# A change to a kernel

A Trainium2 kernel in Tile. Each change is traced through the code before it is run; then its result is given, and at the end why.

## The inputs

From the reference program:

~~~python
D_MODEL = 1024
BATCH = 1
SEQ = 1024
DEPTH = 1
DEC_BATCH = 1
DEC_SEQ = 32
PAST_LEN = 2048
CHUNK = 64
QBLK = 128
PE_DIM = 256
DA_HEADS = 4
DA_HD = 64
DA_VD = 2 * DA_HD
RT_HEADS = 4
RT_KD = 128
RT_VD = 128
D_FF = 2816
CONV_W = 3
N_BUCKETS = 32
MAX_DIST = 128
EPS = 1e-6
ROPE_BASE = 10000.0
DA_Q = DA_HEADS * 2 * DA_HD
DA_K = DA_HEADS * 2 * DA_HD
DA_V = DA_HEADS * DA_VD
RT_Q = RT_HEADS * RT_KD
RT_K = RT_HEADS * RT_KD
RT_V = RT_HEADS * RT_VD
RT_G = RT_HEADS * RT_VD
IN_WIDTHS = (DA_Q, DA_K, DA_V, RT_Q, RT_K, RT_V, RT_G, D_MODEL, D_MODEL)
D_IN = DA_Q + DA_K + DA_V + RT_Q + RT_K + RT_V + RT_G + 2 * D_MODEL
kernel_name = "diffattn_retention_parallel_streaming_encoder"
_first_inputs = setup_inputs
_narrow_inputs = setup_inputs
~~~

The reference program's inputs, by name, type and shape:

~~~text
x_prompt: float32 [1, 1024, 1024]
x_sample: float32 [1, 32, 1024]
p_prompt: float32 [1, 1, 1024, 256]
p_sample: float32 [1, 1, 32, 256]
cache_k: float32 [1, 1, 2048, 4, 128]
cache_v: float32 [1, 1, 2048, 4, 128]
state_ret: float32 [1, 1, 4, 128, 128]
state_conv: float32 [1, 1, 2, 2816]
rel_bias: float32 [32, 4]
g_mix: float32 [1, 1024]
w_in: float32 [1, 1024, 5632]
g_q: float32 [1, 64]
g_k: float32 [1, 64]
lam_q1: float32 [1, 64]
lam_k1: float32 [1, 64]
lam_q2: float32 [1, 64]
lam_k2: float32 [1, 64]
g_da: float32 [1, 128]
g_rt: float32 [1, 128]
w_bd: float32 [1, 512, 1024]
w_br: float32 [1, 512, 1024]
w_o: float32 [1, 1024, 1024]
g_ffn: float32 [1, 1024]
w_g: float32 [1, 1024, 2816]
w_u: float32 [1, 1024, 2816]
conv_w: float32 [1, 3, 2816]
conv_b: float32 [1, 2816]
w_d: float32 [1, 2816, 1024]
g_pe: float32 [1, 1024]
w_pe: float32 [1, 256, 1024]
w_pg: float32 [1, 1024, 1024]
~~~

## The kernel

This version passes the check below. Parts that the changes do not touch are left out, as marked.

~~~python
from contextlib import ExitStack
import numpy as np
import concourse.bass as bass
import concourse.tile as tile
from concourse import mybir
from concourse._compat import with_exitstack
F32 = mybir.dt.float32
F32R = mybir.dt.float32r
I32 = mybir.dt.int32
AF = mybir.ActivationFunctionType
ALU = mybir.AluOpType
AX = mybir.AxisListType
SEQ, DEC, D, PAST, FF, PED = 1024, 32, 1024, 2048, 2816, 256
T = SEQ + DEC
H = 4
KD = D // 128
NT = SEQ // 128
NF = FF // 128
NKT = PAST // 128
HT = T // 2
SC = HT // 2
CW = 352
CHUNKS = [(i * CW, CW) for i in range(T // CW)]
EPS = 1e-6
LAM0 = 0.2
MAGIC = 1597463007.0
C_RM, C_F, C_V, C_MASK, C_J, C_JS = 0, 512, 576, 590, 846, 974
C_ID = C_JS + 64
NC_CONST = C_ID + 128
def _gamma(h):
    return 1.0 - 2.0 ** (-5.0 - h)
def _constants():
    c = np.zeros((128, NC_CONST), np.float64)
    i = np.arange(128)
    j = np.arange(256)
    c[:, C_MASK:C_MASK + 256] = np.where((i[:, None] < 64) & (j[None, :] >= 192), -1e30, 0.0)
    c[127 - i, C_J + i] = 1.0
    c[i, C_ID + i] = 1.0
    for m in range(2):
        q = np.arange(32)
        c[127 - q, C_JS + m * 32 + q] = 1.0
    scale = 128.0 ** -0.5
    for h in range(H):
        g = _gamma(h)
        c[:, C_RM + h * 128:C_RM + (h + 1) * 128] = np.where(
            i[None, :] >= i[:, None], g ** (-(i[:, None] + 1.0)) * scale, 0.0)
        c[:, C_V + h] = g ** (i + 1.0)
# ... lines 48 to 60 left out
    large = 8 + (np.log(nf / np.float32(8)) / np.float32(np.log(16.0)) * np.float32(8)).astype(np.int32)
    bucket = np.where(rel > 0, 16, 0) + np.where(n < 8, n, np.minimum(large, 15))
    hot = np.zeros((32, 384), np.float32)
    hot[bucket, np.arange(383)] += 1.0
    hot[15, :383] -= 1.0
    return c.astype(np.float32), rot.astype(np.float32), hot
@with_exitstack
def layer_kernel(ctx: ExitStack, tc: tile.TileContext, I, O):
    nc = tc.nc
    V, S, PE, G = nc.vector, nc.scalar, nc.tensor, nc.gpsimd
    def pool(name, bufs=1, stack=ctx, **kw):
        return stack.enter_context(tc.tile_pool(name=name, bufs=bufs, **kw))
    dram = pool("scratch", space=bass.MemoryType.DRAM)
    const = pool("const")
    wp = pool("wp")
    mp = pool("mp")
    sp = pool("sp")
    ap_ = pool("act")
    pg = pool("pg", bufs=3, space=bass.MemoryType.PSUM)
    ps_ = pool("ps", bufs=3, space=bass.MemoryType.PSUM)
    pm = pool("pm", bufs=2, space=bass.MemoryType.PSUM)
    d_xT = dram.tile([KD * 128, T], F32, name="d_xT")
    d_od = dram.tile([H * 128, T], F32, name="d_od")
    d_or = dram.tile([H * 128, T], F32, name="d_or")
    d_gt = dram.tile([2 * KD * 128, T], F32, name="d_gt")
    d_h = dram.tile([KD * 128, T], F32, name="d_h")
    d_pp = dram.tile([KD * 128, T], F32, name="d_pp")
    d_s = dram.tile([NF * 128, T], F32, name="d_s")
    d_vs = dram.tile([DEC, H * 128], F32, name="d_vs")
    d_b = dram.tile([H, 384], F32, name="d_b")
    def load(out, in_):
        nc.sync.dma_start(out=out, in_=in_)
    def store(out, in_):
        G.dma_start(out=out, in_=in_)
    def gt(n=512):
        return pg.tile([128, 512], F32, name="gt", tag="g")[:, :n]
    def st(n=512):
        return ps_.tile([128, 512], F32, name="st", tag="s")[:, :n]
    def mt(n=512):
        return pm.tile([128, 512], F32, name="mt", tag="m")[:, :n]
    def mtile(n=512, dt=F32):
        return mp.tile([128, n], dt, name="mtile", tag="M", bufs=3)
    def etile():
        return mp.tile([128, CW], F32, name="etile", tag="E", bufs=3)
    def small(n, name="sm", bufs=6):
        return sp.tile([128, n], F32, name=name, tag=f"{name}{n}", bufs=bufs)
    def copy(out, in_):
        return S.activation(out, in_, AF.Copy)
    def after(ins, other):
        tc.add_manual_dep(ins.ins, other.ins.name,
                          mybir.DependencyInfo(mybir.DependencyClass.NoSync, mybir.DependencyReason.DATA),
                          reason="order")
        return ins
    def rsqrt_steps(y, ss, n, scale, eps=EPS):
        v = small(n, "rsv", 2)
        t = small(n, "rst", 2)
        V.tensor_scalar(out=v, in0=ss, scalar1=scale, scalar2=eps, op0=ALU.mult, op1=ALU.add)
        yield
        V.tensor_scalar(out=y.bitcast(I32), in0=v.bitcast(I32), scalar1=-0.5, scalar2=MAGIC,
                        op0=ALU.mult, op1=ALU.add)
        yield
        for _ in range(3):
# ... lines 123 to 127 left out
            yield
    def rsqrt(y, ss, n, scale, eps=EPS):
        for _ in rsqrt_steps(y, ss, n, scale, eps):
            pass
    ident = const.tile([128, 128], F32, name="ident")
# ... lines 133 to 135 left out
    ones = const.tile([128, 1], F32, name="ones")
    V.memset(ones, 1.0)
    convw = const.tile([128, 110], F32, name="convw")
    cvec = const.tile([128, 49], F32, name="cvec")
    convb = cvec[:, 0:22]
    gffn, gpe = cvec[:, 30:38], cvec[:, 38:46]
    gmix = const.tile([128, 8], F32, name="gmix")
    gda = const.tile([128, 3], F32, name="gda")
# ... lines 144 to 147 left out
    def vectors():
# ... lines 149 to 151 left out
        S.dma_start(out=vraw[0:22, 128:256], in_=I["conv_b"].rearrange("o (f p) -> (o f) p", p=128))
        for n, nm in enumerate(("g_mix", "g_ffn", "g_pe")):
            S.dma_start(out=vraw[22 + 8 * n:30 + 8 * n, 128:256], in_=I[nm].rearrange("o (f p) -> (o f) p", p=128))
        S.dma_start(out=vraw[46:47, 128:256], in_=I["g_da"])
        S.dma_start(out=vraw[47:48, 128:256], in_=I["g_rt"])
# ... lines 157 to 163 left out
        V.tensor_scalar(out=gda[:, 0:1], in0=cvec[:, 46:47], scalar1=1.0 - LAM0, scalar2=None, op0=ALU.mult)
        V.tensor_scalar(out=gda[:, 1:2], in0=cvec[:, 47:48], scalar1=0.5, scalar2=None, op0=ALU.mult)
        V.tensor_scalar(out=gda[:, 2:3], in0=cvec[:, 48:49], scalar1=0.125, scalar2=None, op0=ALU.mult)
    def load_w(pieces, width=1024):
        raw = wp.tile([128, 1024], F32, name="wraw", tag="raw", bufs=2)
        for o, w, src in pieces:
            if len(src.shape) == 3:
                k = src.shape[1]
                load(raw[:, 0:width].rearrange("p (k c) -> p k c", k=k)[:, :, o:o + w], src)
            else:
                load(raw[:, o:o + w], src)
        return raw
    def split_w(pieces, width=1024):
        raw = pieces if not isinstance(pieces, list) else load_w(pieces, width)
        parts = []
        for c in range(0, width, 512):
            hi = wp.tile([128, 512], F32R, name="whi", tag="hi", bufs=6)
            lo = wp.tile([128, 512], F32R, name="wlo", tag="lo", bufs=6)
            r = raw[:, c:c + 512]
            S.activation(hi, r, AF.Copy)
            V.tensor_tensor(out=lo, in0=r, in1=hi.bitcast(F32), op=ALU.subtract)
            parts.append((hi, lo))
        return lambda c0, n: tuple(x[:, c0 % 512:c0 % 512 + n] for x in parts[c0 // 512])
    def w_unit(w, cols, kt=KD, late_split=False):
        halves = []
        for h0 in range(0, kt, 4):
            pcs, o = [], 0
            for c0, wd in cols:
                pcs.append((o, wd, w[h0 * 128:(h0 + 4) * 128, c0:c0 + wd].rearrange("(k p) c -> p k c", p=128)))
                o += wd
            halves.append(load_w(pcs) if late_split else split_w(pcs))
        if late_split:
            return halves
        return w_get(halves)
    def w_get(halves):
        return lambda k: halves[k // 4]((k % 4) * 256, 256)
    def mm3(ps, ws, xs, first=True, last=True):
        n = len(ws)
        for i in range(n):
            (wh, wl), (xh, xl) = ws[i], xs[i]
            PE.matmul(ps, wh, xh, start=first and i == 0, stop=False)
            PE.matmul(ps, wh, xl, start=False, stop=False)
            PE.matmul(ps, wl, xh, start=False, stop=last and i == n - 1)
    def split_x(hi, lo, src, scale=None):
        if scale is None:
            S.activation(hi, src, AF.Copy)
            V.tensor_tensor(out=lo, in0=src, in1=hi.bitcast(F32), op=ALU.subtract)
        else:
            S.activation(hi, src, AF.Copy, scale=scale)
            V.scalar_tensor_tensor(out=lo, in0=src, scalar=scale, in1=hi.bitcast(F32),
                                   op0=ALU.mult, op1=ALU.subtract)
    def fm(get, j, xs, c0, n):
        ps = gt(n)
        ks = range(len(xs))
        mm3(ps, [tuple(a[:, j * 128:(j + 1) * 128] for a in get(k)) for k in ks],
            [tuple(a[:, c0:c0 + n] for a in xs[k]) for k in ks])
        return ps
    def act_pair(pl, tag, bufs):
        return tuple(pl.tile([128, T], F32R, name="apair", tag=tag, bufs=bufs) for _ in range(2))
    def bcast_rows(dst, r):
        for b0 in range(0, T, 512):
            n = min(512, T - b0)
            ps = mt()
            for o in range(0, n, 128):
                k = min(128, n - o)
                t = (b0 + o) // 128
                PE.matmul(ps[:, o:o + k], r[0:k, t:t + 1].to_broadcast([k, 128]), ident[0:k, 0:k],
                          start=True, stop=True)
            V.tensor_copy(dst[:, b0:b0 + n], ps[:, :n])
    rstd_b = const.tile([128, T], F32, name="rstd_b")
    w_in = I["w_in"][0]
    A = [act_pair(ap_, "A", 16) for _ in range(KD)]
    def gate_unit(u):
        get = w_unit(w_in, [(3584 + u * 256, 256)])
        for j in range(2):
            for c0, n in CHUNKS:
                ps = fm(get, j, A, c0, n)
                z = etile()
                V.tensor_tensor(out=z[:, :n], in0=ps, in1=rstd_b[:, c0:c0 + n], op=ALU.mult)
                S.activation(z[:, :n], z[:, :n], AF.Tanh, scale=0.5)
                r0 = (u * 2 + j) * 128
                store(d_gt[r0:r0 + 128, c0:c0 + n], z[:, :n])
    with ExitStack() as p1s:
        p1 = pool("p1", stack=p1s)
        def ftile(dt=F32):
            return p1.tile([128, T], dt, name="ft", tag="F", bufs=6)
        def ztile():
            return p1.tile([128, 8, 128], F32, name="zt", tag="Z", bufs=3)
        def vtile():
            return p1.tile([128, 8, 128], F32, name="vt", tag="V", bufs=3)
        def ptile(dt=F32):
            return p1.tile([128, 1024], dt, name="pt", tag="P", bufs=3)
        def otile():
            return p1.tile([128, 8, 128], F32, name="ot", tag="O", bufs=1)
        asam = p1.tile([128, KD, 64], F32R, name="asam")
        ssx = const.tile([128, 9], F32, name="ssx")
        V.memset(ssx, 1.0)
        rstd = const.tile([128, 9], F32, name="rstd")
        def tok(t):
            return 128 if t < 8 else 32
        def qk_weights(h, late_split=False):
            return w_unit(w_in, [(h * 128, 128), (512 + h * 128, 128)], late_split=late_split)
# ... lines 266 to 274 left out
        def step():
            if steps:
                next(steps.pop(0)[0], None)
# ... lines 278 to 330 left out
        cst = p1.tile([128, C_MASK], F32, name="cst")
        cosr = p1.tile([128, T], F32, name="cosr")
        sinr = p1.tile([128, T], F32, name="sinr")
        def rotary_tables():
            load(cst, I["c_cst"][:, 0:C_MASK])
            for i in range(2):
                load(cosr[64 * i:64 * i + 64, :], I["c_rot"][0:64, :])
                load(sinr[64 * i:64 * i + 64, :], I["c_rot"][64:128, :])
            bcast_rows(rstd_b, rstd)
            V.tensor_tensor(out=cosr, in0=cosr, in1=rstd_b, op=ALU.mult)
            V.tensor_tensor(out=sinr[0:64, :], in0=sinr[0:64, :], in1=rstd_b[0:64, :], op=ALU.mult)
            V.scalar_tensor_tensor(out=sinr[64:128, :], in0=sinr[64:128, :], scalar=-1.0, in1=rstd_b[64:128, :],
                                   op0=ALU.mult, op1=ALU.mult)
            V.scalar_tensor_tensor(out=sgn, in0=cst[:, C_V + 13:C_V + 14], scalar=nlam,
                                   in1=cst[:, C_V + 12:C_V + 13], op0=ALU.mult, op1=ALU.add)
        gk = p1.tile([128, 64], F32, name="gk")
        S.dma_start(out=gk, in_=I["g_k"].to_broadcast([128, 64]))
        lam2 = p1.tile([128, 2], F32, name="lam2")
        nlam = p1.tile([128, 1], F32, name="nlam")
        sgn = p1.tile([128, 1], F32, name="sgn")
        rb = p1.tile([32, 4], F32, name="rb")
        bias = p1.tile([128, H, 256], F32, name="bias")
        bias_s = p1.tile([128, 2, 160], F32, name="bias_s")
# ... lines 354 to 382 left out
        qs = p1.tile([128, H, 128], F32R, name="qs")
# ... lines 384 to 386 left out
        ks_h = p1.tile([128, H, 32], F32R, name="ks_h")
        ks_l = p1.tile([128, H, 32], F32R, name="ks_l")
        vrs = p1.tile([32, H, 128], F32, name="vrs")
        def tok_unit(get, evac):
            for t in range(9):
                n = 128 if t < 8 else 32
# ... lines 393 to 408 left out
        def qk_unit(h):
            z = [ztile(), ztile()]
            zs = p1.tile([32, 2, 128], F32, name="zs", tag="zs", bufs=1)
            def evac(t, ps):
                if t < 8:
                    for i in range(2):
                        S.activation(z[i][:, t, :], ps[:, i * 128:i * 128 + 128], AF.Copy, scale=rstd[:, t:t + 1])
                else:
                    S.activation(zs, ps.rearrange("p (a b) -> p a b", a=2), AF.Copy, scale=rstd[0:32, 8:9])
# ... lines 418 to 483 left out
            def evac(t, ps):
                if t < 8:
                    for i in range(2):
                        S.activation(v2[i][:, t, :], ps[:, i * 128:i * 128 + 128], AF.Copy, scale=rstd[:, t:t + 1])
                else:
                    dst = vrs[:, 2 * hp:2 * hp + 2, :].rearrange("p a b -> p (a b)") if not outs else ps
                    V.tensor_scalar(out=dst, in0=ps, scalar1=rstd[0:32, 8:9], scalar2=None, op0=ALU.mult)
                    if outs:
                        store(O["v_sample"][0, 0, :, 2 * hp:2 * hp + 2, :].rearrange("p h d -> p (h d)"), ps)
                        store(d_vs[:, hp * 256:hp * 256 + 256], ps)
# ... lines 494 to 498 left out
        def out_ss(n):
            ss = small(n, "ssn", 2)
            V.memset(ss, 1.0)
            return ss
        def out_evac(dst, src, ss, scale=1.0):
            S.activation(dst, src, AF.Square, scale=scale, accum_out=ss)
            S.activation(dst, src, AF.Copy, scale=scale)
        def head_norm(o3, ss, n):
            np_ = o3.shape[0]
            r = small(n, "rn", 2)
            rsqrt(r, ss, n, 1.0 / 128)
            V.tensor_tensor(out=o3, in0=o3, in1=r[0:np_, :].unsqueeze(2).to_broadcast([np_, n, 128]), op=ALU.mult)
# ... lines 511 to 673 left out
        def gr_unit(hp):
            get = w_unit(w_in, [(3072 + hp * 256, 256)])
            for j in range(2):
                g = ftile()
                for c0, n in CHUNKS:
                    ps = fm(get, j, A, c0, n)
                    z, t = etile(), etile()
                    V.tensor_tensor(out=z[:, :n], in0=ps, in1=rstd_b[:, c0:c0 + n], op=ALU.mult)
                    S.activation(t[:, :n], z[:, :n], AF.Tanh, scale=0.5)
                    V.scalar_tensor_tensor(out=g[:, c0:c0 + n], in0=t[:, :n], scalar=1.0, in1=z[:, :n],
                                           op0=ALU.add, op1=ALU.mult)
                sgr[2 * hp + j] = g
        def ret(h):
            q, k = qkr.pop(h)
            v = vts.pop(h)
            g = sgr.pop(h)
            gam = _gamma(h)
            gq = cst[:, C_V + h:C_V + h + 1]
# ... lines 692 to 695 left out
            os_ = p1.tile([32, 1, 128], F32, name="os_", tag="os_", bufs=1)
# ... lines 697 to 716 left out
            for b in range(2):
# ... lines 718 to 722 left out
                V.tensor_tensor(out=at.rearrange("p (a b) -> p a b", a=4), in0=ps.rearrange("p (a b) -> p a b", a=4),
                                in1=rm.unsqueeze(1).to_broadcast([128, 4, 128]), op=ALU.mult)
                po = mt()
                for i in range(4):
# ... lines 727 to 751 left out
            rsqrt(orr, oss, 9, 1.0 / 128)
            V.tensor_tensor(out=o, in0=o, in1=orr[:, 0:8].unsqueeze(2).to_broadcast([128, 8, 128]), op=ALU.mult)
            V.tensor_scalar(out=os_[:, 0, :], in0=os_[:, 0, :], scalar1=orr[0:32, 8:9], scalar2=None, op0=ALU.mult)
            for b in range(3):
# ... lines 756 to 778 left out
        att(1)
        qk_prep(2)
        v_unit(1024, 1, True)
        gate_unit(1)
        qk_unit(3)
        att(2)
        gate_unit(2)
        gate_unit(3)
        qk_prep(3)
        att(3)
        gate_unit(4)
        gr_unit(0)
        att_sample(0)
        v_unit(2560, 0, False)
        qkr_unit(0)
        ret(0)
        qkr_unit(2)
        qkr_unit(1)
        ret(1)
        att_sample(1)
        v_unit(2560, 1, False)
        gr_unit(1)
        ret(2)
        qkr_unit(3)
        ret(3)
        gate_unit(5)
        gate_unit(6)
    lp = pool("late")
    def xtile(dt=F32):
        return lp.tile([128, T], dt, name="lx", tag="X", bufs=13)
    def ytile(n=T, dt=F32):
        return lp.tile([128, n], dt, name="ly", tag="Y", bufs=6, padded_shape=[128, 1060])
    def snap():
        return lp.tile([128, SC], F32, name="snap", tag="S", bufs=8)
    on = [0]
    def o_tile():
        on[0] += 1
        return xtile(F32R) if on[0] <= 13 else ytile(dt=F32R)
    outs = {}
    for nm, src in (("d", d_od), ("r", d_or)):
        for h in range(H):
            hi, lo = o_tile(), o_tile()
            raw = ytile()
            load(raw, src[h * 128:(h + 1) * 128, :])
            split_x(hi, lo, raw)
            outs[nm, h] = (hi, lo)
    for u in range(7, 8):
        gate_unit(u)
    xd = [outs["d", h] for h in range(H)]
    xr = [outs["r", h] for h in range(H)]
    mix = [[ap_.tile([128, 2, HT], F32R, name="mix", tag="A", bufs=16) for _ in range(2)] for _ in range(KD)]
    for u in range(4):
        gd = w_unit(I["w_bd"][0], [(u * 256, 256)], 4)
        gr = w_unit(I["w_br"][0], [(u * 256, 256)], 4)
        for j in range(2):
            m = u * 2 + j
            td, tr = ytile(), ytile()
            load(td, d_gt[m * 128:(m + 1) * 128, :])
            load(tr, d_gt[(KD + m) * 128:(KD + m + 1) * 128, :])
            for c0, n in CHUNKS:
                cs = slice(c0, c0 + n)
                pd = fm(gd, j, xd, c0, n)
                pr = fm(gr, j, xr, c0, n)
                t1, t2 = etile(), etile()
                V.scalar_tensor_tensor(out=t1[:, :n], in0=td[:, cs], scalar=1.0, in1=pd, op0=ALU.add, op1=ALU.mult)
                V.scalar_tensor_tensor(out=t2[:, :n], in0=tr[:, cs], scalar=1.0, in1=pr, op0=ALU.add, op1=ALU.mult)
                V.tensor_tensor(out=t1[:, :n], in0=t1[:, :n], in1=t2[:, :n], op=ALU.add)
                for a, e in ((c0, min(c0 + n, HT)), (max(c0, HT), c0 + n)):
                    if a < e:
                        mt_, o = mix[m][a // HT], a // HT * HT
                        split_x(mt_[:, 0, a - o:e - o], mt_[:, 1, a - o:e - o], t1[:, a - c0:e - c0])
    def sq_add(acc, src, m):
        if acc is None:
            acc = ytile()
            S.activation(acc, src, AF.Square)
            return acc
        sq = ytile()
        for c0, n in CHUNKS if m == KD - 1 else [(0, T)]:
            cs = slice(c0, c0 + n)
            S.activation(sq[:, cs], src[:, cs], AF.Square)
            (V if m >= KD - 2 else G).tensor_tensor(out=acc[:, cs], in0=acc[:, cs], in1=sq[:, cs], op=ALU.add)
        return acc
    def rms_rows(acc):
        ps = mt(16)
        ss = small(9, "ss9", 1)
        V.memset(ss, 1.0)
        for t in range(9):
            n = 128 if t < 8 else 32
            PE.matmul(ps[0:n, t:t + 1], acc[:, t * 128:t * 128 + n], ones, start=True, stop=True)
        V.tensor_copy(ss[:, 0:8], ps[:, 0:8])
        V.tensor_copy(ss[0:32, 8:9], ps[0:32, 8:9])
        r = small(9, "r9", 1)
        rsqrt(r, ss, 9, 1.0 / D)
        rb_ = ytile()
        for b0, pt in ((0, mt()), (512, st()), (1024, st())):
            n = min(512, T - b0)
            for o in range(0, n, 128):
                k = min(128, n - o)
                t = (b0 + o) // 128
                PE.matmul(pt[:, o:o + k], r[0:k, t:t + 1].to_broadcast([k, 128]), ident[0:k, 0:k],
                          start=True, stop=True)
            if b0 == 512:
                copy(rb_[:, b0:b0 + n], pt)
            else:
                V.tensor_copy(rb_[:, b0:b0 + n], pt[:, :n])
        return rb_
    seq_last = [None]
    def seq(ins):
        if seq_last[0] is not None:
            after(ins, seq_last[0])
        seq_last[0] = ins
    ORDER = ("b11", "b21", "t2", "t1", "t3", "t4", "b22")
    KH = KD // 2
    ops = {nm: [] for nm in ORDER}
    def build(items):
        todo = []
        def low():
            t, src, scale = todo.pop(0)
            if scale is None:
                seq(V.tensor_tensor(out=t[:, 1, :], in0=src, in1=t[:, 0, :].bitcast(F32), op=ALU.subtract))
            else:
                seq(V.scalar_tensor_tensor(out=t[:, 1, :], in0=src, scalar=scale, in1=t[:, 0, :].bitcast(F32),
                                           op0=ALU.mult, op1=ALU.subtract))
        for nm, prep, src, scale in items:
            if prep is not None:
                seq(prep())
            if nm is None:
                continue
            pl, tag, bufs = (ap_, "A", 16) if ORDER.index(nm) < 4 else (lp, "X", 13)
            t = pl.tile([128, 2, HT], F32R, name="op" + nm, tag=tag, bufs=bufs)
            S.activation(t[:, 0, :], src, AF.Copy, scale=1.0 if scale is None else scale)
            ops[nm].append(t)
            todo.append((t, src, scale))
            if len(todo) > 2:
                low()
# ... lines 914 to 916 left out
    def normed(b, k, kk, c):
        def f():
            return V.scalar_tensor_tensor(out=b[k], in0=b[k], scalar=gffn[:, kk:kk + 1], in1=rb1[:, c:c + HT],
                                          op0=ALU.mult, op1=ALU.mult)
        return f
    def summed(out, in0, in1, op):
        return lambda: V.tensor_tensor(out=out, in0=in0, in1=in1, op=op)
    hx = [xtile() for _ in range(KD)]
    b11, b12 = ([f[:, c:c + HT] for f in hx[0:KH]] for c in (0, HT))
    b21, b22 = ([f[:, c:c + HT] for f in hx[KH:KD]] for c in (0, HT))
    kept = None
    def rms_half(t0, facc):
        nonlocal rb1
        ps = mt(16)
        ss = small(5, "ss5", 2)
        V.memset(ss, 1.0)
        for t in range(5):
            n = 128 if t < 4 else HT - 512
# ... lines 935 to 950 left out
    for hf in range(2):
        t0 = hf * HT
        facc = None
        for i, u in enumerate(range(4) if hf == 0 else range(3, -1, -1)):
# ... lines 955 to 959 left out
            for j in range(2):
# ... lines 961 to 965 left out
                for c0 in (0, SC):
                    ps = fm(get, j, xs, c0, SC)
                    V.scalar_tensor_tensor(out=hm[:, c0:c0 + SC], in0=ps, scalar=0.5, in1=xT[:, c0:c0 + SC],
                                           op0=ALU.mult, op1=ALU.add)
                store(d_h[m * 128:(m + 1) * 128, t0:t0 + HT], hm)
                if facc is None:
                    facc = ytile()[:, 0:HT]
                    S.activation(facc, hm, AF.Square)
                else:
                    sq = ytile()[:, 0:HT]
                    cs = [(0, HT)] if i < 3 or j == 0 else [(0, SC), (SC, HT)]
                    for a, e in cs:
                        S.activation(sq[:, a:e], hm[:, a:e], AF.Square)
                        V.tensor_tensor(out=facc[:, a:e], in0=facc[:, a:e], in1=sq[:, a:e], op=ALU.add)
            if hf == 0 and i == 1:
                pT = [tuple(xtile(F32R) for _ in range(2)) for _ in range(2)]
                for b in range(3):
                    w = 512 if b < 2 else 32
                    pr = ytile()[:, 0:1024].rearrange("p (a c) -> p a c", a=4)
                    if b < 2:
                        load(pr, I["p_prompt"][0, 0, b * 512:(b + 1) * 512, :].rearrange("(a p) c -> p a c", p=128))
                    else:
                        load(pr[0:32, 0, :], I["p_sample"][0, 0])
                    for k in range(2):
                        ps = st()
                        for c in range(0, w, 128):
                            n = min(128, w)
                            PE.transpose(ps[:, c:c + n], pr[0:n, c // 128, k * 128:(k + 1) * 128], ident[0:n, 0:n])
                        split_x(pT[k][0][:, b * 512:b * 512 + w], pT[k][1][:, b * 512:b * 512 + w], ps[:, :w])
            if hf == 1 and i == 0:
                rms_half(0, first)
            elif hf == 1 and i < 3:
                build([("b11", normed(b11, k, k, 0), b11[k], None) for k in range(KH)] if i == 1 else
                      [("b21", normed(b21, k, k + KH, 0), b21[k], None) for k in range(KH)])
        first = first if hf else facc
    rms_half(HT, facc)
    for u in range(4):
        get = w_get([split_w([(0, 256, I["w_pe"][0, :, u * 256:u * 256 + 256].rearrange("(k p) c -> p k c", p=128))],
                             width=512)])
        for j in range(2):
            m = u * 2 + j
            for c0, n in CHUNKS:
                ps = fm(get, j, pT, c0, n)
                z = etile()
                copy(z[:, :n], ps)
                load(d_pp[m * 128:(m + 1) * 128, c0:c0 + n], z[:, :n])
    t1, t3 = [], []
    for k in range(KH):
        tt = ytile()
        t1.append(tt[:, 0:HT])
        t3.append(tt[:, HT:T])
    items = []
    for k in range(KH):
        items += [(None, normed(b22, k, k + KH, HT), None, None), (None, normed(b12, k, k, HT), None, None),
                  (None, summed(t3[k], b22[k], b12[k], ALU.subtract), None, None),
                  (None, summed(t1[k], b11[k], b12[k], ALU.subtract), None, None),
                  ("t2", summed(b11[k], t3[k], b11[k], ALU.add), b11[k], -1.0)]
    items += [("t1", None, t1[k], None) for k in range(KH)]
    items += [("t3", None, t3[k], None) for k in range(KH)]
    items += [("t4", summed(b21[k], b11[k], b21[k], ALU.subtract), b21[k], None) for k in range(KH)]
    items += [("b22", None, b22[k], None) for k in range(KH)]
    build(items)
    def half_w(src):
        hi = wp.tile([128, 512], F32R, name="whi", tag="hi", bufs=6)
        lo = wp.tile([128, 512], F32R, name="wlo", tag="lo", bufs=6)
        h3, l3 = (x.rearrange("p (k c) -> p k c", k=4) for x in (hi, lo))
        S.activation(h3, src, AF.Copy)
        V.tensor_tensor(out=l3, in0=src, in1=h3.bitcast(F32), op=ALU.subtract)
        return hi, lo
    def strassen_w(w, c0):
        r0 = wp.tile([128, 1024], F32, name="wraw", tag="raw", bufs=2)
        r1 = lp.tile([128, 1024], F32, name="wraw1", tag="raw1", bufs=2)
# ... lines 1038 to 1041 left out
        g = {}
        g["b11"] = half_w(a11)
        g["b21"] = half_w(a12)
        g["t4"] = half_w(a22)
        G.tensor_tensor(out=a22, in0=a22, in1=a21, op=ALU.add)
        G.tensor_tensor(out=a21, in0=a21, in1=a11, op=ALU.add)
        G.tensor_tensor(out=a11, in0=a11, in1=a22, op=ALU.add)
        g["t2"] = half_w(a11)
        g["t1"] = half_w(a22)
        g["t3"] = half_w(a21)
        G.tensor_tensor(out=a12, in0=a12, in1=a11, op=ALU.add)
        g["b22"] = half_w(a12)
        return g
    def strassen(g, x, put):
        cs = [0, SC]
        B = [gt(SC) for _ in cs]
        E = [mt(SC) for _ in cs]
        Dp = [st(SC) for _ in cs]
        s1, s2, s3 = ([snap() for _ in cs] for _ in range(3))
        def product(ps, nm, c0, start):
            wh, wl = g[nm]
            n = len(x[nm])
            for k in range(n):
                ws = slice(k * 128, k * 128 + 128)
                xh, xl = x[nm][k][:, 0, c0:c0 + SC], x[nm][k][:, 1, c0:c0 + SC]
                PE.matmul(ps, wh[:, ws], xh, start=start and k == 0, stop=False, skip_group_check=True)
                PE.matmul(ps, wh[:, ws], xl, start=False, stop=False, skip_group_check=True)
                PE.matmul(ps, wl[:, ws], xh, start=False, stop=k == n - 1, skip_group_check=True)
        for i, c in enumerate(cs):
            product(B[i], "b11", c, True)
            copy(s1[i], B[i])
        for i, c in enumerate(cs):
            product(E[i], "b21", c, True)
            put(0, c, s1[i], E[i])
        for i, c in enumerate(cs):
            product(B[i], "t2", c, False)
            copy(s2[i], B[i])
        for i, c in enumerate(cs):
            product(Dp[i], "t1", c, True)
        for i, c in enumerate(cs):
            product(B[i], "t3", c, False)
            copy(s3[i], B[i])
            put(1, HT + c, s3[i], Dp[i])
        for i, c in enumerate(cs):
            product(B[i], "t4", c, False)
            put(1, c, None, B[i])
        for i, c in enumerate(cs):
            product(Dp[i], "b22", c, False)
            put(0, HT + c, s2[i], Dp[i])
    cout = const.tile([128, 4, NF], F32, name="cout")
    def put_rows(dst, gap):
        def put(i, c0, sn, ps):
            pieces = [(c0, c0 + SC)]
            if c0 + SC > SEQ:
                pieces = [(c0, SEQ), (SEQ, c0 + SC)]
            for a, b in pieces:
                o = dst[i][:, a + (gap if a >= SEQ else 0):b + (gap if a >= SEQ else 0)]
                p = ps[:, a - c0:b - c0]
                if sn is None:
                    S.activation(o, p, AF.Copy, scale=-1.0)
                elif i:
                    V.scalar_tensor_tensor(out=o, in0=p, scalar=-1.0, in1=sn[:, a - c0:b - c0],
                                           op0=ALU.mult, op1=ALU.subtract)
                else:
                    V.tensor_tensor(out=o, in0=p, in1=sn[:, a - c0:b - c0], op=ALU.add)
        return put
    for b in range(NF // 2):
        wg = strassen_w(I["w_g"][0], b * 256)
        gg = [ytile(1060) for _ in range(2)]
        for j in range(2):
            ft = 2 * b + j
            V.memset(gg[j][:, 0:2], 0.0)
            V.tensor_copy(gg[j][:, 1026:1028], convw[:, 66 + ft:110:NF])
        strassen(wg, ops, put_rows([g[:, 2:1060] for g in gg], 2))
        ys = []
        for j in range(2):
            ft, g = 2 * b + j, gg[j]
            V.tensor_copy(cout[:, 0:2, ft], g[:, 1024:1026])
            V.tensor_copy(cout[:, 2:4, ft], g[:, 1058:1060])
            y = ytile(1060)[:, 0:1058]
            V.tensor_scalar(out=y, in0=g[:, 0:1058], scalar1=convw[:, ft:ft + 1], scalar2=convb[:, ft:ft + 1],
                            op0=ALU.mult, op1=ALU.add)
            V.scalar_tensor_tensor(out=y, in0=g[:, 1:1059], scalar=convw[:, NF + ft:NF + ft + 1], in1=y,
                                   op0=ALU.mult, op1=ALU.add)
            V.scalar_tensor_tensor(out=y, in0=g[:, 2:1060], scalar=convw[:, 2 * NF + ft:2 * NF + ft + 1], in1=y,
                                   op0=ALU.mult, op1=ALU.add)
            S.activation(y, y, AF.Gelu_apprx_tanh)
            ys.append(y)
        wu = strassen_w(I["w_u"][0], b * 256)
        ss = [ytile() for _ in range(2)]
        strassen(wu, ops, put_rows(ss, 0))
        for j in range(2):
            ft = 2 * b + j
            for a, e, o in ((0, SEQ, 0), (SEQ, T, 2)):
                G.tensor_tensor(out=ss[j][:, a:e], in0=ss[j][:, a:e], in1=ys[j][:, a + o:e + o], op=ALU.mult)
            load(d_s[ft * 128:(ft + 1) * 128, :], ss[j])
    ps = mt()
    PE.transpose(ps[0:88, 0:128], cout.rearrange("p a f -> p (a f)"), ident)
    ct = mtile()
    V.tensor_copy(ct[0:88, 0:128], ps[0:88, 0:128])
    store(O["conv_prompt"].rearrange("o b w (f p) -> (o b w f) p", p=128), ct[0:44, 0:128])
    store(O["conv_sample"].rearrange("o b w (f p) -> (o b w f) p", p=128), ct[44:88, 0:128])
    hT = [None] * KD
    f2 = []
    acc2 = [None]
    nx = [0]
    def f2_tile():
        nx[0] += 1
        if nx[0] <= 5:
            return xtile(F32R)
        return ap_.tile([128, T], F32R, name="f2", tag="A", bufs=16)
    def fin(m):
        fp = (f2_tile(), f2_tile())
        acc2[0] = sq_add(acc2[0], hT[m], m)
        for c0, n in CHUNKS if m == KD - 1 else [(0, T)]:
            cs = slice(c0, c0 + n)
            split_x(fp[0][:, cs], fp[1][:, cs], hT[m][:, cs], gpe[:, m:m + 1])
        f2.append(fp)
    for k0 in [0] + list(range(2, NF, 4)):
        r = 4 if k0 else 2
        xs = []
        for k in range(k0, k0 + r):
            raw = ytile() if k0 > 2 else ap_.tile([128, T], F32, name="sraw", tag="A", bufs=16)
            load(raw, d_s[k * 128:(k + 1) * 128, :])
            hi, lo = (ap_.tile([128, T], F32R, name="sA", tag="A", bufs=16) for _ in range(2))
            split_x(hi, lo, raw)
            xs.append((hi, lo))
        for u in range(4):
            get = w_get([split_w([(0, 256, I["w_d"][0, k0 * 128:(k0 + r) * 128, u * 256:u * 256 + 256].rearrange(
                "(k p) c -> p k c", p=128))], width=r * 256)])
            for j in range(2):
                m = u * 2 + j
                if not k0:
                    hT[m] = xtile()
                    load(hT[m], d_h[m * 128:(m + 1) * 128, :])
                for c0, n in CHUNKS:
                    ps = fm(get, j, xs, c0, n)
                    V.tensor_tensor(out=hT[m][:, c0:c0 + n], in0=hT[m][:, c0:c0 + n], in1=ps, op=ALU.add)
                if k0 + r == NF:
                    fin(m)
    rb2 = rms_rows(acc2[0])
    for u in range(4):
        get = w_unit(I["w_pg"][0], [(u * 256, 256)])
        for j in range(2):
            m = u * 2 + j
            pp = ytile()
            load(pp, d_pp[m * 128:(m + 1) * 128, :])
            for c0, n in CHUNKS if m < KD - 1 else [(0, 448), (448, 448), (896, 160)]:
                cs = slice(c0, c0 + n)
                pq = fm(get, j, f2, c0, n)
                z = etile() if n <= CW else mtile()
                V.tensor_tensor(out=z[:, :n], in0=pq, in1=rb2[:, cs], op=ALU.mult)
                S.activation(z[:, :n], z[:, :n], AF.Tanh, scale=0.5)
                V.scalar_tensor_tensor(out=z[:, :n], in0=z[:, :n], scalar=1.0, in1=pp[:, cs], op0=ALU.add, op1=ALU.mult)
                V.scalar_tensor_tensor(out=hT[m][:, cs], in0=z[:, :n], scalar=0.5, in1=hT[m][:, cs],
                                       op0=ALU.mult, op1=ALU.add)
            put = load if m == KD - 1 else store
            for t0, t1 in ((0, 4), (4, 8), (8, 9)) if m < KD - 1 else ((0, 4), (4, 7), (7, 9)):
                ps = mt()
                yt = mtile()
                w = (min(t1, 8) - t0) * 128
                for t in range(t0, t1):
                    n = 128 if t < 8 else 32
                    PE.transpose(ps[0:n, (t - t0) * 128:(t - t0) * 128 + 128], hT[m][:, t * 128:t * 128 + n], ident)
                if w:
                    copy(yt[:, 0:w], ps[:, 0:w])
                    put(O["y_prompt"][0, t0 * 128:t0 * 128 + w, m * 128:(m + 1) * 128].rearrange(
                        "(a p) f -> p a f", p=128), yt[:, 0:w].rearrange("p (a f) -> p a f", f=128))
                if t1 == 9:
                    V.tensor_copy(yt[0:32, w:w + 128], ps[0:32, w:w + 128])
                    put(O["y_sample"][0, :, m * 128:(m + 1) * 128], yt[0:32, w:w + 128])
_INS = ["x_prompt", "x_sample", "p_prompt", "p_sample", "cache_k", "cache_v", "state_ret", "state_conv",
        "rel_bias", "g_mix", "w_in", "g_q", "g_k", "lam_q1", "lam_k1", "lam_q2", "lam_k2", "g_da", "g_rt",
        "w_bd", "w_br", "w_o", "g_ffn", "w_g", "w_u", "conv_w", "conv_b", "w_d", "g_pe", "w_pe", "w_pg"]
_OUTS = [("y_prompt", (1, SEQ, D)), ("y_sample", (1, DEC, D)),
         ("k_prompt", (1, 1, SEQ, H, 128)), ("v_prompt", (1, 1, SEQ, H, 128)),
# ... lines 1218 to 1220 left out
def kernel(**inputs):
# ... lines 1222 to 1225 left out
    vals = [(n, np.ascontiguousarray(inputs[n])) for n in _INS]
    vals += list(zip(("c_cst", "c_rot", "c_hot"), _constants()))
    for name, a in vals:
        arrays[f"in_{name}"] = a
        ins[name] = nc.dram_tensor(f"in_{name}", a.shape, mybir.dt.from_np(a.dtype), kind="ExternalInput").ap()
    for name, shape in _OUTS:
        outs[name] = nc.dram_tensor(f"out_{name}", shape, F32, kind="ExternalOutput").ap()
    with tile.TileContext(nc, schedule_with_timeline_sim=True) as tc:
        layer_kernel(tc, ins, outs)
    r = _run(nc, [arrays], core_ids=[0])
    return tuple(r.results[0][f"out_{name}"] for name, _ in _OUTS)
~~~

## The check

Each version is built for the chip and then run in the instruction-level simulator with its race detector on. The run must end, and the outputs must be finite and agree with the reference within bounds. A version can fail by a data race, a semaphore race, a deadlock, NaN or inf, wrong values, a read of memory that it has not written, or a refusal by the build. The simulator fills memory that was never written with NaN and refuses most reads of bytes that still belong to an earlier tile. Tile gives a tile its slot at its first write; tiles of one tag take their slots in the order in which the code first writes them, while other ready work may be reordered; a deadlock over slots is found when the kernel is built. The race detector takes semaphore waits and drains, with what follows from them, as order. Queue order serves between TensorE's matmuls and transposes, except in the row-tile case below; on another engine it does not order a compute instruction's write after an earlier compute instruction's read, whatever the distance. It also counts as data races, when nothing orders them, two engines on one PSUM bank and 32-partition quadrant, reads included; two matmuls from different row tiles of one tiling mode into one bank and quadrant; and two Pool instructions in which different Q7 cores both read or both write the same 16 partitions, the cores being counted from each operand's start partition. A wait on an engine's compute instruction covers its earlier compute instructions. Most reads of SBUF or PSUM bytes last written under another tensor's name are refused, padding included.

## Change 1, to the kernel above

~~~diff
--- before.py
+++ after.py
@@ -17,6 +17,7 @@
 NT = SEQ // 128
 NF = FF // 128
 NKT = PAST // 128
+NB = NF // 2
 HT = T // 2
 SC = HT // 2
 CW = 352
@@ -85,7 +86,7 @@
     d_gt = dram.tile([2 * KD * 128, T], F32, name="d_gt")
     d_h = dram.tile([KD * 128, T], F32, name="d_h")
     d_pp = dram.tile([KD * 128, T], F32, name="d_pp")
-    d_s = dram.tile([NF * 128, T], F32, name="d_s")
+    d_q = dram.tile([7 * NB * 128, HT], F32, name="d_q")
     d_vs = dram.tile([DEC, H * 128], F32, name="d_vs")
     d_b = dram.tile([H, 384], F32, name="d_b")
     def load(out, in_):
@@ -803,11 +804,13 @@
         ret(3)
         gate_unit(5)
         gate_unit(6)
-    lp = pool("late")
+    lps = ctx.enter_context(ExitStack())
+    lp = pool("late", stack=lps)
+    ybufs = 6
     def xtile(dt=F32):
         return lp.tile([128, T], dt, name="lx", tag="X", bufs=13)
     def ytile(n=T, dt=F32):
-        return lp.tile([128, n], dt, name="ly", tag="Y", bufs=6, padded_shape=[128, 1060])
+        return lp.tile([128, n], dt, name="ly", tag="Y", bufs=ybufs, padded_shape=[128, 1060])
     def snap():
         return lp.tile([128, SC], F32, name="snap", tag="S", bufs=8)
     on = [0]
@@ -1089,6 +1092,10 @@
             product(Dp[i], "b22", c, False)
             put(0, HT + c, s2[i], Dp[i])
     cout = const.tile([128, 4, NF], F32, name="cout")
+    QROWS = ("b11", "t2", "b21", "b22", "t3", "t1", "t4")
+    def q_rows(n, cnt, b, nb=1):
+        v = d_q.rearrange("(n b p) c -> n b p c", n=7, p=128)[n:n + cnt, b:b + nb]
+        return v.rearrange("n b p c -> p (n b) c") if cnt == 1 or nb == 1 else None
     def put_rows(dst, gap):
         def put(i, c0, sn, ps):
             pieces = [(c0, c0 + SC)]
@@ -1134,21 +1141,42 @@
             ft = 2 * b + j
             for a, e, o in ((0, SEQ, 0), (SEQ, T, 2)):
                 G.tensor_tensor(out=ss[j][:, a:e], in0=ss[j][:, a:e], in1=ys[j][:, a + o:e + o], op=ALU.mult)
-            load(d_s[ft * 128:(ft + 1) * 128, :], ss[j])
+        (b11_, b12_), (b21_, b22_), (t3_, t1_) = ((x[:, 0:HT], x[:, HT:T]) for x in (ss[0], ss[1], ys[0]))
+        t4_ = ys[1][:, 0:HT]
+        V.tensor_tensor(out=t3_, in0=b22_, in1=b12_, op=ALU.subtract)
+        V.tensor_tensor(out=t1_, in0=b11_, in1=b12_, op=ALU.subtract)
+        V.tensor_tensor(out=b12_, in0=t3_, in1=b11_, op=ALU.add)
+        V.tensor_tensor(out=t4_, in0=b12_, in1=b21_, op=ALU.subtract)
+        for n, x in ((0, ss[0]), (2, ss[1]), (4, ys[0])):
+            load(q_rows(n, 2, b), x[:, 0:T].rearrange("p (n c) -> p n c", n=2))
+        load(q_rows(6, 1, b), t4_.unsqueeze(1))
     ps = mt()
     PE.transpose(ps[0:88, 0:128], cout.rearrange("p a f -> p (a f)"), ident)
     ct = mtile()
     V.tensor_copy(ct[0:88, 0:128], ps[0:88, 0:128])
     store(O["conv_prompt"].rearrange("o b w (f p) -> (o b w f) p", p=128), ct[0:44, 0:128])
     store(O["conv_sample"].rearrange("o b w (f p) -> (o b w f) p", p=128), ct[44:88, 0:128])
-    hT = [None] * KD
-    f2 = []
+    lps.close()
+    PRODUCTS = ("b21", "b11", "t1", "t2", "t3", "b22", "t4")
+    dn = pool("down")
+    hT = [dn.tile([128, T], F32, name="hT", tag="H", bufs=KD) for _ in range(KD)]
+    for m in range(KD):
+        load(hT[m], d_h[m * 128:(m + 1) * 128, :])
+    r2 = (rstd_b, dn.tile([128, T], F32, name="r2", tag="R", bufs=1))
+    rr = [r2[u // 2][:, u % 2 * HT:u % 2 * HT + HT] for u in range(4)]
+    sbs = ctx.enter_context(ExitStack())
+    sb = pool("sums", stack=sbs)
+    wsum = [None] * 4
+    wv = I["w_d"][0].rearrange("(b j p) c -> j p b c", j=2, p=128)
+    f2 = [None] * KD
     acc2 = [None]
     nx = [0]
     def f2_tile():
         nx[0] += 1
-        if nx[0] <= 5:
-            return xtile(F32R)
+        if nx[0] <= 6:
+            return dn.tile([128, T], F32R, name="f2q", tag="Q", bufs=6)
+        if nx[0] == 7:
+            return dn.tile([128, T], F32R, name="f2r", tag="R", bufs=1)
         return ap_.tile([128, T], F32R, name="f2", tag="A", bufs=16)
     def fin(m):
         fp = (f2_tile(), f2_tile())
@@ -1156,29 +1184,115 @@
         for c0, n in CHUNKS if m == KD - 1 else [(0, T)]:
             cs = slice(c0, c0 + n)
             split_x(fp[0][:, cs], fp[1][:, cs], hT[m][:, cs], gpe[:, m:m + 1])
-        f2.append(fp)
-    for k0 in [0] + list(range(2, NF, 4)):
-        r = 4 if k0 else 2
-        xs = []
-        for k in range(k0, k0 + r):
-            raw = ytile() if k0 > 2 else ap_.tile([128, T], F32, name="sraw", tag="A", bufs=16)
-            load(raw, d_s[k * 128:(k + 1) * 128, :])
-            hi, lo = (ap_.tile([128, T], F32R, name="sA", tag="A", bufs=16) for _ in range(2))
-            split_x(hi, lo, raw)
-            xs.append((hi, lo))
+        f2[m] = fp
+    xo = {}
+    def stage(n, b):
+        nm = PRODUCTS[n]
+        q = QROWS.index(nm)
+        if n == 0:
+            if b % 2 == 0:
+                c = min(2, NB - b)
+                staged = ap_.tile([128, 2, HT], F32, name="stg", tag="A", bufs=16)
+                load(staged[:, 0:c, :], q_rows(q, 1, b, c))
+                xo["raw", b], xo["raw", b + 1] = staged[:, 0, :], staged[:, 1, :]
+            return
+        raw = dn.tile([128, HT], F32, name="stg", tag="T", bufs=3)
+        load(raw, q_rows(q, 1, b)[:, 0, :])
+        split_row(n, b, raw)
+    def split_row(n, b, raw):
+        if n % 2 and b < 6:
+            t = dn.tile([128, 2, HT], F32R, name="oq", tag="Q", bufs=6)
+        else:
+            t = ap_.tile([128, 2, HT], F32R, name="oq", tag="A", bufs=16)
+        split_x(t[:, 0, :], t[:, 1, :], raw, -1.0 if PRODUCTS[n] == "t2" else None)
+        xo[n, b] = t
+    nraw = [1]
+    def raw_w(i, j, u, own=None, wide=None):
+        src = wv[j][:, :, u * 256 + i * 128:u * 256 + i * 128 + 128]
+        nraw[0] += 1
+        if wide is None:
+            wide = nraw[0] % 2
+        if own is None and not wide:
+            ta, tb = (wp.tile([128, 1024], F32, name="wraw", tag="raw", bufs=2) for _ in range(2))
+            load(ta.rearrange("p (k c) -> p k c", c=128), src[:, 0:8, :])
+            load(tb[:, 0:384].rearrange("p (k c) -> p k c", c=128), src[:, 8:NB, :])
+            return [ta[:, 0:512], ta[:, 512:1024], tb[:, 0:384]]
+        t = own if own is not None else dn.tile([128, NB * 128], F32, name="wr", tag="W", bufs=1)
+        load(t.rearrange("p (k c) -> p k c", c=128), src)
+        return [t[:, 0:512], t[:, 512:1024], t[:, 1024:1408]]
+    def add_w(dst, src):
+        for x, y in zip(dst, src):
+            G.tensor_tensor(out=x, in0=x, in1=y, op=ALU.add)
+        return dst
+    def product_w(n, u):
+        nm = PRODUCTS[n]
+        if nm == "b21":
+            w = raw_w(0, 1, u)
+        elif nm == "b11":
+            w = raw_w(0, 0, u)
+        elif nm == "t4":
+            w = raw_w(1, 1, u)
+        elif nm == "t1":
+            t = sb.tile([128, NB * 128], F32, name="wsum", tag="B", bufs=4)
+            w = wsum[u] = add_w(raw_w(1, 0, u, own=t), raw_w(1, 1, u, wide=u % 2))
+        elif nm == "t2":
+            w = add_w(wsum[u], raw_w(0, 0, u))
+        elif nm == "b22":
+            w = add_w(wsum[u], raw_w(0, 1, u))
+        else:
+            w = add_w(raw_w(0, 0, u, wide=u % 2), raw_w(1, 0, u, wide=1 - u % 2))
+        parts = []
+        for x in w:
+            c = x.shape[1]
+            hi = wp.tile([128, 512], F32R, name="whi", tag="hi", bufs=6)
+            lo = wp.tile([128, 512], F32R, name="wlo", tag="lo", bufs=6)
+            split_x(hi[:, :c], lo[:, :c], x)
+            parts.append((hi, lo))
+        return [tuple(y[:, k % 4 * 128:k % 4 * 128 + 128] for y in parts[k // 4]) for k in range(NB)]
+    def acc_into(dst, src, op=ALU.add):
+        V.tensor_tensor(out=dst, in0=dst, in1=src, op=op)
+    for b in range(NB):
+        stage(0, b)
+    for b in range(NB):
+        split_row(0, b, xo.pop(("raw", b)))
+    for n, nm in enumerate(PRODUCTS):
+        if n == 6:
+            sbs.close()
+            lp, ybufs = pool("last"), 5
         for u in range(4):
-            get = w_get([split_w([(0, 256, I["w_d"][0, k0 * 128:(k0 + r) * 128, u * 256:u * 256 + 256].rearrange(
-                "(k p) c -> p k c", p=128))], width=r * 256)])
-            for j in range(2):
-                m = u * 2 + j
-                if not k0:
-                    hT[m] = xtile()
-                    load(hT[m], d_h[m * 128:(m + 1) * 128, :])
-                for c0, n in CHUNKS:
-                    ps = fm(get, j, xs, c0, n)
-                    V.tensor_tensor(out=hT[m][:, c0:c0 + n], in0=hT[m][:, c0:c0 + n], in1=ps, op=ALU.add)
-                if k0 + r == NF:
+            ws = product_w(n, u)
+            he, ho = hT[2 * u], hT[2 * u + 1]
+            for c0 in (0, SC):
+                ps = gt(SC)
+                mm3(ps, ws, [(xo[n, k][:, 0, c0:c0 + SC], xo[n, k][:, 1, c0:c0 + SC]) for k in range(NB)])
+                a, b_ = slice(c0, c0 + SC), slice(HT + c0, HT + c0 + SC)
+                if nm == "b21":
+                    acc_into(he[:, a], ps)
+                elif nm == "b11":
+                    copy(rr[u][:, a], ps)
+                    acc_into(he[:, a], ps)
+                elif nm == "t1":
+                    acc_into(he[:, b_], ps)
+                    acc_into(ho[:, b_], ps, ALU.subtract)
+                elif nm in ("t2", "t3"):
+                    acc_into(rr[u][:, a], ps)
+                elif nm == "b22":
+                    acc_into(he[:, b_], ps)
+                else:
+                    acc_into(ho[:, a], ps, ALU.subtract)
+            if nm == "t2":
+                acc_into(he[:, HT:T], rr[u])
+            elif nm == "t3":
+                acc_into(ho[:, HT:T], rr[u], ALU.subtract)
+                acc_into(ho[:, 0:HT], rr[u], ALU.subtract)
+            if n < 6:
+                for b in range(3 * u, min(3 * u + 3, NB)):
+                    stage(n + 1, b)
+            else:
+                for m in ((0, 2), (4, 6), (1, 3), (5, 7))[u] if u < 3 else ():
                     fin(m)
+    fin(5)
+    fin(7)
     rb2 = rms_rows(acc2[0])
     for u in range(4):
         get = w_unit(I["w_pg"][0], [(u * 256, 256)])
~~~

### Trace

1. Hunks in order.
 - `NB = FF`-derived 11 is added.
 - DRAM tile `d_s` becomes `d_q`, [7*11*128, 528].
 - `lp` gets its own stack `lps`, and `ytile` takes `bufs=ybufs` (6).
 - `QROWS` and `q_rows` index `d_q`.
 - After the up-projection, the `ss` and `ys` tiles are combined by DVE and stored as seven row groups.
 - `lps.close()` is followed by pool `down` (tags H, R, Q, T, W) and pool `sums` (tag B). `rstd_b` is reused through `rr`, and `f2_tile` draws on Q, R and A.
 - The down projection becomes seven products with `stage`, `split_row`, `raw_w`, `product_w`, and `fin` in a new order. Pool `last` supplies Y with 5 buffers.

2. Algebra. `wv` splits rows as `(b j p)`, so row = 256b+128j+p, which matches `ft = 2 * b + j`. `raw_w(i, j, u)` is A_ij (output i, contraction j). The stored operands are t3 = b22-b12, t1 = b11-b12, T = t3+b11 written over b12, and t4 = T-b21. Weights: t1 uses S = A21+A22, t2 uses S+A11 with the operand scaled by -1.0, b22 uses S+A11+A12, t3 uses A11+A21, and t4 uses A22.
 - `rr` = A11·b11 - (S+A11)T after t2.
 - he right = S·t1 + rr + (S+A11+A12)b22. The S terms are b11-b12-T+b22 = 0, the A11 terms are b11-T+b22 = b12, and A12·b22 remains. This is C12.
 - With rr' = rr + (A11+A21)t3, ho right = -S·t1 - rr' = S·b22 - A21(b22-b12) = A22·b22+A21·b12. This is C22.
 - ho left = -rr' - A22·t4. Here -rr' = A21·b11 + A22·T, and subtracting A22(T-b21) gives A21·b11+A22·b21. This is C21.
 - he left = A12·b21 + A11·b11.
 All four blocks hold. The sum of `rr` into he comes at t2, before t3 alters `rr`, as needed.

3. Does each `d_q` group carry the named operand? Stores are `(0, ss[0])` (b11, T), `(2, ss[1])` (b21, b22), `(4, ys[0])` (t3, t1), and group 6 (t4). `QROWS` is b11, t2, b21, b22, t3, t1, t4. They agree. `ys[j]` is 1058 wide, so columns to 1056 exist. GpSimd reads `ys` before DVE overwrites them; these are tracked tile accesses. t3 is written first, t1 next, and then b12 is overwritten, so both readers of b12 come before the write.

4. `q_rows` shapes. For a store, cnt=2 and nb=1 slice to [2,1,128,528] and rearrange to [128,2,528], matching `x[:, 0:T].rearrange(...)`. The merged `(n b)` has a size-1 b, so one stride suffices mathematically. For a load with cnt=1, nb=2 the result is [128,2,528]. At b=10, c=1 and only `staged[:, 0:1, :]` is loaded. Key `("raw", 11)` refers to the unwritten half. Is it read? The pops run over `range(NB)`, ending at 10, so it is not.

5. Slots of tag A (16). Stage 0 makes 6 staged tiles, then 11 split tiles. The 17th first write needs staged tile 0, which is free after splits 0 and 1. During n=0, A holds 11. `stage(1, b)` puts b=0..5 in Q and b=6..10 in A: 16 in all. During n=1, `stage(2, b)` takes 11 A slots; the n=0 tiles have had their last matmul, and 5 + 11 = 16. The pattern repeats at n=3 and n=5, and Q is refilled only when the previous odd product is over (n=1 tiles free before the stage at n=2).
 At n=6: 11 A slots are in use. fin(0), fin(2) take 4 Q, fin(4) takes Q 5 and 6, and fin(6) takes R and one A. At u=2, fin(1), fin(3) take four A: 11+1+4 = 16. fin(5), fin(7) take four more after u=3, whose matmuls depend on none of them. No cycle.

6. Are the rows final when `fin` reads them? t4 changes only `ho[:, a]`, so even rows are final after n=5. Row 1 ends at u=0, row 3 at u=1, row 5 at u=2, row 7 at u=3. Calls for 1 and 3 are at u=2; 5 and 7 come after the loop. `f2[m] = fp` keeps index order. `(V if m >= KD - 2 else G)` merely changes engines, with tracked dependencies.

7. Tag R (1). `r2[1]` is last read at t3 (n=4). The seventh f2 tile is first written at n=6, so the slot is free. `rstd_b` was last read in `gate_unit(7)`; `rr[0]` and `rr[1]` first write it at b11 over columns 0..263 and 264..527 of each half, complete before any accumulation.

8. Weights staging. Tag `raw` has 2 slots. A narrow `raw_w` takes both; can one product need two narrow loads? For t3 `wide=u % 2` and `wide=1 - u % 2`, one of each. For t1 one load goes to B and one to W or raw. The rest load once beside wsum. Hence W (1 slot) is also never wanted twice. Piece widths are 512, 512, 384 in both forms, so `zip` pairs equal shapes. hi/lo need 3 of 6 slots per product, and k=8..10 index columns 0..383 of part 2. `tb[:, 384:]` is never read. wsum's four tiles fill B, live from n=2 to n=5.

9. PSUM. `gt(SC)` is 264 fp32, inside one bank. `mm3` runs 33 matmuls with one start and one stop, in order on TensorE. For b11 ACT copies `ps` and DVE then adds it, both in one bank; Tile serializes engines on a bank. Each DVE accumulation has one PSUM input; SBUF pairs all start at partition 0. GpSimd touches only SBUF in `add_w`, always the same partitions per core.

10. DRAM order. `hT` loads from `d_h` follow stores of both halves, and `d_q` reads follow its stores. Both are Tile tiles, so the accesses carry completion waits. The Trainium skill's "DMA: Bandwidth & Descriptors" gives the completion semaphore as the only order between DMAs, and that is what the framework emits.

11. Pools. `lps.close()` frees X, Y, S, raw1. Between that and `lp, ybufs = pool("last"), 5` no `ytile`, `xtile` or `snap` call occurs. `fin` first runs at n=6, after the rebinding, and the closures see the new `lp`. Y then holds acc, sq, rb and pp, within 5. The accumulator is live once throughout, and `pp` recycles.

12. Space. Late pool: 13*4224 + 6*4256 + 8*1056 + 2*4096 = 54912+25536+8448+8192 = 97088. New: H 33792, R 4224, Q 25344, T 6336, W 5632 = 75328, plus B 22528 = 97856, 768 bytes more. With `last`, 75328 + 5*4256 = 96608. Below them: act 67584, wp 32768, mp 10368, const about 5984 from printed lines, which is 116704 without sp. Old sum 213792 already exceeds 212992 (208 KiB), and the old code builds, so the effective limit is above that figure. Phase p1 may have been a higher peak than late, but its tiles are partly left out. The total cannot be formed exactly; growth of 768 bytes is small and stays a residual risk.

13. Precision. Every product keeps the three-term hi/lo form. Sums of up to four weight blocks and three activation blocks enlarge operands modestly, as the up-projection already does with similar sums. Values should remain near fp32 quality.

14. Weighing. No certain fault is found. The riskiest new access is the reuse of tag A and Q slots across products with `fin`, closed by the 11+5=16 count and by `fin` of 5 and 7 standing after the last matmuls. What remains open is the 768-byte growth and the size-1 merge in `q_rows`. The forecast is a pass, with a build refusal as the next likely result.

Verdict before the run: it passes the check (chance of passing: 84 in 100).

### Result

The version passed the check. It also gave the right result on a Trainium2 chip.

## Why change 1 passed

A near version deadlocked:

~~~text
DeadlockException: Deadlock detected!
Tile wr_18868 (needed by I-18869, InstDMACopy from kernel.py::93) is waiting for a slot of tag 'W' of pool 'down' (bufs=1); all of that tag's slots are held by wr_18661.
Tile wraw_18555 (needed by I-18557, InstDMACopy from kernel.py::93) is waiting for a slot of tag 'raw' of pool 'wp' (bufs=2); all of that tag's slots are held by wraw_18551, wraw_18552.
[cut]
~~~

From that version to this one:

~~~diff
--- before.py
+++ after.py
@@ -1207,10 +1207,11 @@
         split_x(t[:, 0, :], t[:, 1, :], raw, -1.0 if PRODUCTS[n] == "t2" else None)
         xo[n, b] = t
-    nraw = [0]
-    def raw_w(i, j, u, own=None):
+    nraw = [1]
+    def raw_w(i, j, u, own=None, wide=None):
         src = wv[j][:, :, u * 256 + i * 128:u * 256 + i * 128 + 128]
-        if own is None:
-            nraw[0] += 1
-        if own is None and nraw[0] % 3 != 2:
+        nraw[0] += 1
+        if wide is None:
+            wide = nraw[0] % 2
+        if own is None and not wide:
             ta, tb = (wp.tile([128, 1024], F32, name="wraw", tag="raw", bufs=2) for _ in range(2))
             load(ta.rearrange("p (k c) -> p k c", c=128), src[:, 0:8, :])
@@ -1234,5 +1235,5 @@
         elif nm == "t1":
             t = sb.tile([128, NB * 128], F32, name="wsum", tag="B", bufs=4)
-            w = wsum[u] = add_w(raw_w(1, 0, u, own=t), raw_w(1, 1, u))
+            w = wsum[u] = add_w(raw_w(1, 0, u, own=t), raw_w(1, 1, u, wide=u % 2))
         elif nm == "t2":
             w = add_w(wsum[u], raw_w(0, 0, u))
@@ -1240,5 +1241,5 @@
             w = add_w(wsum[u], raw_w(0, 1, u))
         else:
-            w = add_w(raw_w(0, 0, u), raw_w(1, 0, u))
+            w = add_w(raw_w(0, 0, u, wide=u % 2), raw_w(1, 0, u, wide=1 - u % 2))
         parts = []
         for x in w:
~~~

The easiest place to break was `product_w` for t3. `add_w(raw_w(0, 0, u, wide=u % 2), raw_w(1, 0, u, wide=1 - u % 2))` needs both operands alive at once. A narrow load takes both `raw` slots (`bufs=2`) and a wide one takes the single `W` slot, so two loads of one kind cannot coexist. The paired arguments give one of each for every u.

The near version chose by `nraw[0] % 3 != 2`. Counting only calls without `own`, b21, b11, t1 and t2 make 16. The t3 pairs are then 17/18, 19/20, 21/22 and 23/24. Calls 21 and 22 leave remainders 0 and 1, so both are narrow and need four `raw` slots. The adds free neither operand before the second is loaded.

The message shows `wraw_18555` waiting while `wraw_18551` and `wraw_18552` hold the tag, likely that u=2 pair. The `W` line is likely a consequence: `wr_18661` fits call 23 and `wr_18868` call 26, the next two wide loads.

The rule comes from the message and the code: a tile waits for a slot of its tag, and an operand keeps its slot until its last reader. The other products request at most one temporary from these tags per u, with `wsum` in `B` where a sum is needed.

The trace in hindsight. Step 8 decided it: "one of each" for t3 is what the near version's run shows to matter, though step 14 named the A and Q slots as riskiest. False in step 8: "The rest load once beside wsum"; only t2 and b22 do, while b21, b11 and t4 load once with no `wsum`. False in step 13: "three activation blocks"; t4 = b22-b12+b11-b21 combines four. Recounted and right: 16 `A` slots, 33 matmuls, 97856 against 97088 bytes, growth 768. The result settles the space doubt of step 12 and the size-1 merge in `q_rows`. Step 13's precision claim was a judgement, now borne out by the passing values.

To carry over. When two staged operands of one operation draw on tags that hold only one load of each kind, list the kind chosen for both in every trip; a running counter can give the same kind to both, as calls 21 and 22 did here.
